# A change to a kernel

A Trainium2 kernel in Tile. Each change is traced through the code before it is run; then its result is given, and at the end why.

## The inputs

From the reference program:

~~~python
D_MODEL = 2048
BATCH = 1
SEQ = 256
DEPTH = 1
MIX_WIDTH = D_MODEL
MLA_WIDTH = D_MODEL // 2
HGRN_WIDTH = MIX_WIDTH - MLA_WIDTH
MLA_HEADS = 8
MLA_V_DIM = MLA_WIDTH // MLA_HEADS
MLA_NOPE_DIM = 128
MLA_ROPE_DIM = 64
MLA_Q_RANK = D_MODEL // 4
MLA_KV_RANK = D_MODEL // 8
ROPE_BASE = 10000.0
Q_BLOCK = 128
HGRN_HEADS = 8
HGRN_KEY_DIM = 128
HGRN_VAL_DIM = HGRN_WIDTH // HGRN_HEADS
HGRN_QK_WIDTH = HGRN_HEADS * HGRN_KEY_DIM
HGRN_CHUNK = 64
D_FF = 4 * D_MODEL
NORM_EPS = 1e-6
N_MOD = 6
IN_WIDTH = MLA_Q_RANK + MLA_KV_RANK + MLA_ROPE_DIM + 3 * HGRN_QK_WIDTH + 2 * HGRN_WIDTH
GRID_W = 64
WIN_R = 8
WIN_C = 16
ATTN_HEADS = 8
HEAD_DIM = 128
D_ATTN = ATTN_HEADS * HEAD_DIM
D_CONV = D_MODEL // 2
CONV_WIDTH = 31
CONV_PAD = CONV_WIDTH // 2
D_FF_2 = -(-8 * D_MODEL // (3 * 256)) * 256
EPS = 1e-6
IN_SPLITS = [D_ATTN, D_ATTN, D_ATTN, D_CONV, D_CONV, D_MODEL, D_MODEL]
N_IN = sum(IN_SPLITS)
_drawn_inputs = setup_inputs
def setup_inputs(seed=0):
    out = dict(first_inputs(seed))
    for name, value in second_inputs(seed + 1).items():
        if name != "x":
            out[name + "_2"] = value
    return out
def setup_inputs(seed=0):
    import zlib
    import numpy as np
    out = dict(_drawn_inputs(seed))
    spreads = {}
    factors = {'post_mix_g': 2.77,
     'pre_mlp_g': 2.831,
     'post_mlp_g': 2.819,
     'q_norm_g': 8.0,
     'kv_norm_g': 5.683,
     'hgrn_norm_g': 12.739,
     'hgrn_lb_logits_fwd': 3.093,
     'hgrn_lb_logits_bwd': 3.414,
     'rpb_2': 2.677,
     'conv_ln_b_2': 3.74,
     'b_dw_2': 2.782}
    for name, (base, spread) in spreads.items():
        noise = np.random.default_rng([zlib.crc32(name.encode()), seed]).standard_normal(out[name].shape)
        drawn = base * np.exp(spread * noise) if base else spread * noise
        out[name] = __import__('jax').numpy.asarray(drawn.astype(out[name].dtype))
    for name, factor in factors.items():
        out[name] = (out[name] * factor).astype(out[name].dtype)
    return out
~~~

## The kernel

This version passes the check below. Parts that the changes do not touch are left out, as marked.

~~~python
from contextlib import ExitStack
import numpy as np
import concourse.bass as bass
import concourse.tile as tile
from concourse import mybir
from concourse._compat import with_exitstack
F32 = mybir.dt.float32
F32R = mybir.dt.float32r
U8 = mybir.dt.uint8
I32 = mybir.dt.int32
AF = mybir.ActivationFunctionType
ALU = mybir.AluOpType
AX = mybir.AxisListType
PSUM = bass.MemoryType.PSUM
P = 128
D = 2048
S = 256
KD = D // P
EPS = 1e-6
HEADS = 8
ROPE = 64
MLA_SCALE = 192.0 ** -0.5
NAT_SCALE = 128.0 ** -0.5
# ... lines 24 to 33 stand in the diff
_o = 0
for _n, _w in _LAYOUT:
# ... lines 36 to 38 left out
class Slots:
    def __init__(self, pool, n, dtype, name):
        self.free = [pool.tile([P, 1024], dtype, name=f"{name}{i}") for i in range(n)]
    def get(self, n=1):
        got, self.free = self.free[:n], self.free[n:]
        assert len(got) == n
        return got
    def put(self, *tiles):
        self.free.extend(tiles)
class Split:
    def __init__(self, hi, lo):
        self.hi, self.lo = hi, lo
    def at(self, k, a=0, n=S):
        c = (k % 4) * S + a
        return self.hi[k // 4][:, c:c + n], self.lo[k // 4][:, c:c + n]
    def bank(self, k, n=2):
        c = (k % 4) * S
        return tuple(t[k // 4][:, c:c + n * S].rearrange("p (k t) -> p k t", t=S)
                     for t in (self.hi, self.lo))
@with_exitstack
def body(ctx: ExitStack, tc: tile.TileContext, A: dict, out: bass.AP):
    nc = tc.nc
    pe, act, dve, sp = nc.tensor, nc.scalar, nc.vector, nc.sync
# ... lines 62 to 67 stand in the diff
    def nm(s):
        uid[0] += 1
        return f"{s}_{uid[0]}"
    def tmp(dtype=F32):
        return sm.tile([P, 512], dtype, tag="t", name=nm("t"), bufs=5)
    def stat(n=16):
        return sm.tile([P, 16], F32, tag="st", name=nm("st"), bufs=16)[:, :n]
    def bank():
        return mm.tile([P, 512], F32, tag="mm", name=nm("mm"))
    def axbank():
        return aux.tile([P, 512], F32, tag="aux", name=nm("aux"))
    RA = [ra_pool.tile([P, 1024], F32R, name=f"RA{i}") for i in range(8)]
    pk = const.tile([P, NPACK], F32, name="pk")
    sp.dma_start(pk, A["pack"])
    def col(name, i=0, n=None):
        a, b = OFF[name]
        return pk[:, a + i:(b if n is None else a + i + n)]
    ident = col("ident")
    ones = const.tile([P, P], F32, name="ones")
    dve.memset(ones, 1.0)
    eps = const.tile([P, 1], F32, name="eps")
    dve.memset(eps, EPS)
    cond = const.tile([P, KD, 32], F32, name="cond")
# ... lines 91 to 127 stand in the diff
        pe.matmul(ps, lhs[0], rhs[0], start=False, stop=stop, skip_group_check=skip)
    def unit_act(h, kpairs, srcs, evac, n=512, order="ab"):
        ps = [bank(), bank()]
        last = len(kpairs) - 1
        def one(i, w, half):
            for kk in range(2):
                k = 2 * kpairs[i] + kk
                mm3(ps[half][:, :n], h.at(k, half * P, P),
                    tuple(t[:, kk * n:(kk + 1) * n] for t in w),
                    i == 0 and kk == 0, i == last and kk == 1)
        if order == "ab":
            for i, src in enumerate(srcs):
                w = wload(src, 2 * n)
                for half in range(2):
                    one(i, w, half)
            for half in range(2):
                evac(half, ps[half][:, :n])
        else:
            ws = []
            for i, src in enumerate(srcs):
                ws.append(wload(src, 2 * n))
                one(i, ws[i], 0)
            evac(0, ps[0][:, :n])
            for i in range(len(srcs)):
                one(i, ws[i], 1)
            evac(1, ps[1][:, :n])
    def unit_wst(h, kpairs, srcs, evac):
        ps = [bank(), bank()]
        last = len(kpairs) - 1
        for i, src in enumerate(srcs):
# ... lines 158 to 172 left out
        unit_act(h, kpairs, srcs, ev, order="a_b")
# ... lines 174 to 186 left out
        act.activation(r, ss, AF.Sqrt, bias=eps, scale=1.0 / n)
        dve.reciprocal(r, r)
        return r
    def total(parts):
        s = stat(1)
        dve.tensor_reduce(s, parts, AX.X, ALU.add)
# ... lines 193 to 199 stand in the diff
            for kk in range(2):
                k = 2 * kp + kk
                w = raw[:, kk * 512:kk * 512 + 512]
                if on_pe:
                    c = 32 * (k % 4)
                    pe.matmul(ps[c:c + 32, :], cond[:, k, :], w, start=k < 4, stop=k >= 12,
                              skip_group_check=True)
                elif k == 0:
                    dve.tensor_scalar_mul(acc, w, cond[:, k, 0:1])
                else:
# ... lines 210 to 215 stand in the diff
            pe.matmul(cs[:, c:c + 1], acc[:, c * P:(c + 1) * P], ones[:, 0:1],
                      start=True, stop=True)
        m = mod[part][:, 4 * g:4 * g + 4]
        dve.tensor_add(m, cs[:, 0:4], col("bmod", 16 * part + 4 * g, 4))
        gain = {1: "pre_mix", 4: "pre_mlp", 2: "post_mix", 5: "post_mlp"}.get(part)
        if gain is not None:
            dve.scalar_tensor_tensor(m, m, 1.0 if part in (1, 4) else 0.0,
                                     col(gain, 4 * g, 4), ALU.add, ALU.mult)
# ... lines 224 to 237 stand in the diff
        j = tmp()
        if acc:
            dve.tensor_add(y, y, ps)
            act.activation(j, y, AF.Square, accum_out=ss[:, c:c + 1])
            dve.tensor_mul(y, y, gg)
# ... lines 243 to 283 stand in the diff
        nm_ = stat(2)
        dve.tensor_scalar_mul(nm_, mx, -scale)
        p = tmp().rearrange("p (b k) -> p b k", k=S)
        sums = stat(2)
        for b in range(2):
            act.activation(p[:, b], s[:, b], AF.Exp, bias=nm_[:, b:b + 1], scale=scale,
                           accum_out=sums[:, b:b + 1])
# ... lines 291 to 297 left out
        pt = tmp().rearrange("p (k q) -> p k q", q=S)
        act.copy(pt, pt_ps)
        o = axbank()[:, :S]
        for kt in range(2):
            pe.matmul(o, v[:, kt * 512 + vcols:kt * 512 + vcols + P], pt[:, kt],
# ... lines 303 to 322 stand in the diff
                           accum_out=ssx[half][:, j:j + 1])
        r = rstd_of(total(ssx[half]), D)
        for j in range(2):
            dve.tensor_scalar_mul(xs[half][j], xs[half][j], r)
    for c in range(8):
        ps = axbank()
        for j in range(2):
            for half in range(2):
# ... lines 331 to 338 stand in the diff
    dve.tensor_copy(pos, pos_i)
    cosn = const.tile([P, 2, 32], F32, name="cosn")
# ... lines 341 to 345 left out
    for mult in (2048.0, 1.0):
        dve.tensor_scalar(trn, ang, float(1.0 / (2.0 * np.pi * mult)), MAGIC, ALU.mult, ALU.add)
        dve.tensor_scalar_sub(trn, trn, MAGIC)
        for part in TWO_PI_PARTS:
# ... lines 350 to 359 left out
    lb = const.tile([P, 16], F32, name="lb")
# ... lines 361 to 368 left out
    dve.tensor_scalar(oml, lb, -1.0, 1.0, ALU.mult, ALU.add)
    masks = const.tile([P, 7, P], U8, name="masks")
    for a, n in ((0, 4), (4, 3)):
        t = tmp(I32)[:, :n * P].rearrange("p (l t) -> p l t", t=P)
        sp.dma_start(t, A["masks"][:, a:a + n])
# ... lines 374 to 393 stand in the diff
                if g == 0:
                    act.copy(dst, ps)
                else:
# ... lines 397 to 407 stand in the diff
        return bass.AP(tensor=base.tensor, offset=base.offset,
                       ap=[list(base.ap[0])] + [d for d in dims if d[1] > 1])
# ... lines 410 to 412 left out
        return bass.AP(tensor=base.tensor, offset=base.offset,
                       ap=[list(base.ap[0])] + [d for d in dims if d[1] > 1])
    def gla(g):
        q, ff, fb, v = acc[4 * g:4 * g + 4]
        KS, KP, QS, QP = K2[:, 0], K2[:, 1], Q2[:, 0], Q2[:, 1]
# ... lines 418 to 426 left out
        yield
        for hp in range(2):
            ps = axbank().rearrange("p (h b t) -> p h b t", h=2, b=2)
            for h in range(2):
                for b in range(2):
# ... lines 432 to 438 stand in the diff
        yield
        for lev in range(7):
# ... lines 441 to 445 left out
            for hp in range(2):
                ps = axbank().rearrange("p (h b t) -> p h b t", h=2, b=2)
                for h in range(2):
                    for b in range(2):
                        a = (2 * hp + h) * S + b * P
# ... lines 451 to 457 stand in the diff
                return t.rearrange("p (n u i) -> p n u i", u=2, i=B)
            def tot(t, u):
                return vw(t)[:, :, u, 0:1].broadcast_to([P, 512 // B, B])
            dve.tensor_mul(vw(QP)[:, :, 1], vw(QP)[:, :, 1], tot(ff, 0))
            dve.tensor_mul(vw(KS)[:, :, 0], vw(KS)[:, :, 0], tot(ff, 1))
            dve.tensor_mul(vw(QS)[:, :, 0], vw(QS)[:, :, 0], tot(fb, 1))
            dve.tensor_mul(vw(KP)[:, :, 1], vw(KP)[:, :, 1], tot(fb, 0))
            if B < 64:
                for t in (ff, fb):
# ... lines 467 to 488 stand in the diff
            dve.tensor_reduce(ssq, sq.rearrange("p (h e) -> p h e", e=P), AX.X, ALU.add)
            r = rstd_of(ssq, P)
            for h in range(4):
# ... lines 492 to 500 stand in the diff
        for half in range(2):
            t = tok[half]
            j = tmp()
            ss = stat(1)
            act.activation(j[:, :width], t, AF.Square, accum_out=ss)
            r = rstd_of(ss, width)
# ... lines 507 to 520 left out
    def rope(dst1, dst2, x1, x2, cs, sn, n):
        t = tmp()
        shape = "p (h r) -> p h r"
        ta = t[:, :n].rearrange(shape, r=32)
        tb = t[:, 256:256 + n].rearrange(shape, r=32)
# ... lines 526 to 528 left out
        tc_ = u[:, :n].rearrange(shape, r=32)
        td = u[:, 256:256 + n].rearrange(shape, r=32)
        dve.tensor_mul(tc_, x1, sn)
        dve.tensor_mul(td, x2, cs)
        dve.tensor_sub(dst1, ta, tb)
# ... lines 534 to 551 stand in the diff
            x = kvl[:, b * 512 + 256:b * 512 + 320]
            for rep in range(2):
                if rep == 0:
                    rope(kr[:, b, 0:32].unsqueeze(1), kr[:, b, 32:64].unsqueeze(1),
                         x[:, 0:32].unsqueeze(1), x[:, 32:64].unsqueeze(1),
                         cosn[:, b].unsqueeze(1), sinn[:, b].unsqueeze(1), 32)
                else:
                    dve.tensor_copy(kr[:, b, 64:128], kr[:, b, 0:64])
        ps = axbank()
# ... lines 561 to 595 stand in the diff
                for b in range(2):
                    a = b * 512 + (2 * j + c) * P
# ... lines 598 to 630 stand in the diff
            for c in range(2):
                for b in range(2):
                    a = b * 512 + (2 * j + c) * P
                    pe.transpose(ps[:, c * S + b * P:c * S + b * P + P], hg[g][:, a:a + P], ident)
            hi, lo = hT.bank(8 + 4 * g + 2 * j)
            split(hi, lo, ps.rearrange("p (c t) -> p c t", t=S))
    for h in range(HEADS):
# ... lines 638 to 640 left out
        for b in range(2):
            pe.matmul(s[:, b], lat["qn"][h // 4][:, hc + b * P:hc + b * P + P],
                      lat["kn"][h // 4][:, hc:hc + S], start=True, stop=False)
            qa = (h // 2) * S + b * P
            pe.matmul(s[:, b], lat["qrT"][r0:r0 + ROPE, qa:qa + P], krT[r0:r0 + ROPE, :],
# ... lines 646 to 678 stand in the diff
                    y = chunk(Y[half], c)
                    if first:
                        act.copy(y, ps)
                    else:
                        dve.tensor_add(y, y, ps)
                unit_act(f, range(nkp), [w[c, kp0 + i] for i in range(nkp)], ev)
            return
        ws = {}
        ss = [stat(4), stat(4)]
        for half in range(2):
            for c in range(4):
                ps = bank()
                for i in range(nkp):
                    if half == 0:
                        ws[c, i] = wload(w[c, kp0 + i])
                    for kk in range(2):
                        k = 2 * i + kk
                        mm3(ps, f.at(k, half * P, P),
# ... lines 697 to 705 stand in the diff
        def ev(j, ps):
            r = tmp().rearrange("p (c t) -> p c t", t=S)
            act.activation(r, ps, AF.Relu)
            hi, lo = dst.bank(k0 + 2 * j)
            act.activation(hi, r, AF.Square)
            dve.tensor_mul(r, r, r)
            dve.tensor_sub(lo, r, hi.bitcast(F32))
        srcs = [A["w_up"][c, kp] for kp in range(8)]
        if first:
# ... lines 715 to 721 stand in the diff
            if n:
                for i in range(n):
                    up(c + i, sets[gi % 2], 4 * i, c + i == 0)
            if prev is not None:
# ... lines 726 to 738 stand in the diff
    Vt = [ma.tile([P, 1024], F32, name=f"V{i}") for i in range(2)]
# ... lines 740 to 746 stand in the diff
                 lambda half, ps, c=c: act.copy(Vt[c][:, half * 512:half * 512 + 512], ps),
# ... lines 748 to 754 stand in the diff
    dve.memset(zpad[:, :, 0:pad], 0.0)
    dve.memset(zpad[:, :, pad + S:], 0.0)
    for c in range(2):
        sg, = fs.get()
# ... lines 759 to 767 left out
    def conv():
# ... lines 769 to 779 left out
        ps = axbank()[:, :S]
# ... lines 781 to 786 left out
        ps = axbank()[:, :S]
# ... lines 788 to 798 left out
        act.activation(rs_, ps, AF.Sqrt, bias=eps, scale=1.0 / 1024)
        dve.reciprocal(rs_, rs_)
        for i in range(2):
            c3 = cv[i].rearrange("p (c t) -> p c t", t=S)
            dve.tensor_mul(c3, c3, rs_.unsqueeze(1).broadcast_to([P, 4, S]))
            for j in range(4):
                ct = 4 * i + j
                a = cv[i][:, j * S:(j + 1) * S]
                act.activation(a, a, AF.Silu, scale=col("ln_g", ct, 1), bias=col("ln_b", ct, 1))
            for j in range(2):
                hi, lo = cvT.bank(4 * i + 2 * j)
                split(hi, lo, cv[i][:, j * 512:j * 512 + 512].rearrange("p (c t) -> p c t", t=S))
# ... lines 811 to 829 stand in the diff
            pe.matmul(s_ps[:, b], qt[h // 4][:, hc + b * P:hc + b * P + P],
                      kt_[h // 4][:, hc:hc + S], start=True, stop=True)
        s = tmp().rearrange("p (b k) -> p b k", k=S)
        sp.dma_start(s, A["bias"][h])
        dve.scalar_tensor_tensor(s, s_ps, NAT_SCALE, s, ALU.mult, ALU.add)
# ... lines 835 to 849 stand in the diff
        def ev_g(j, ps, c=c):
# ... lines 851 to 857 stand in the diff
            a = sga[c][:, j * 512:j * 512 + 512].rearrange("p (c t) -> p c t", t=S)
            dve.tensor_mul(a, a, ps)
        def ev_c(j, ps, c=c):
            a = sga[c][:, j * 512:j * 512 + 512].rearrange("p (c t) -> p c t", t=S)
            b = sgb[c][:, j * 512:j * 512 + 512].rearrange("p (c t) -> p c t", t=S)
            dve.tensor_mul(b, b, ps)
            dve.tensor_add(a, a, b)
            hi, lo = mgT.bank(4 * c + 2 * j)
            split(hi, lo, a)
        unit_wst(atT, range(4), [A["w_attn_o_2"][c, kp] for kp in range(4)], ev_a)
        unit_wst(cvT, range(4), [A["w_conv_o_2"][c, kp] for kp in range(4)], ev_c)
# ... lines 869 to 882 stand in the diff
        gt, = gslots.get()
        def ev_g(j, ps):
            act.activation(gt[:, j * 512:j * 512 + 512].rearrange("p (c t) -> p c t", t=S),
                           ps, AF.Silu)
        def ev_u(j, ps):
            a = gt[:, j * 512:j * 512 + 512].rearrange("p (c t) -> p c t", t=S)
            dve.tensor_mul(a, a, ps)
            hi, lo = dst.bank(k0 + 2 * j)
            split(hi, lo, a)
        for c_, ev in ((c, ev_g), (11 + c, ev_u)):
            srcs = [A["w_gate_up_2"][c_, kp] for kp in range(8)]
            if first:
                unit_act_T(hF, range(8), srcs, ev)
# ... lines 896 to 903 stand in the diff
    w = w.reshape(K // 256, 2, P, N // n, n).transpose(3, 0, 2, 1, 4)
    return np.ascontiguousarray(w).reshape(N // n, K // 256, P, 2 * n)
def _cols(v):
    return v.reshape(-1, P).T
# ... lines 908 to 928 left out
def _layout(v):
    w_in = v["w_in"][0]
    o = np.cumsum([0, 512, 256, 64, 1024, 1024, 1024, 1024, 1024])
    col = lambda i, a=0, n=None: np.arange(o[i] + a, o[i + 1] if n is None else o[i] + a + n)
# ... lines 933 to 939 left out
    lbl = np.concatenate([v["hgrn_lb_logits_fwd"].reshape(2, HEADS, P),
                          v["hgrn_lb_logits_bwd"].reshape(2, HEADS, P)], axis=1)
    pack = {
        "ident": np.eye(P, dtype=np.float32),
        "c": _cols(v["c"][0]),
# ... lines 945 to 952 stand in the diff
        "b_dw": _cols(v["b_dw_2"][0]),
        "ln_g": _cols(v["conv_ln_g_2"][0]), "ln_b": _cols(v["conv_ln_b_2"][0]),
        "inv_freq": np.broadcast_to(_inv_freq(), (P, 32)),
    }
    w_kv = np.concatenate([w_in[:, 512:768], w_in[:, 768:832]], axis=1)
    return {
        "x": v["x"][0],
        "positions": np.ascontiguousarray(v["positions"][0].reshape(2, P).T),
# ... lines 961 to 966 stand in the diff
        "w_uq": _tiles(v["w_uq"][0][:, np.concatenate([uq[:, :128].ravel(), uq[:, 128:].ravel()])]),
        "w_ukv": _tiles(v["w_ukv"][0][:, np.concatenate([ukv[:, :128].ravel(),
                                                         ukv[:, 128:].ravel()])]),
        "w_out": _tiles(v["w_out"][0]),
        "w_up": _tiles(v["w_up"][0]),
        "w_down": _tiles(v["w_down"][0]),
# ... lines 973 to 976 left out
        "w_out_2": _tiles(v["w_out_2"][0]),
        "w_gate_up_2": _tiles(v["w_gate_up_2"][0]),
        "w_down_2": _tiles(v["w_down_2"][0]),
    }
def kernel(**inputs):
# ... lines 982 to 986 left out
    for name, a in laid.items():
        a = np.ascontiguousarray(a)
        arrays[f"in_{name}_dram"] = a
        aps[name] = nc.dram_tensor(f"in_{name}_dram", a.shape, mybir.dt.from_np(a.dtype),
                                   kind="ExternalInput").ap()
# ... lines 992 to 996 left out
~~~

## The check

Each version is built for the chip and then run in the instruction-level simulator with its race detector on. The run must end, and the outputs must be finite and agree with the reference within bounds. A version can fail by a data race, a semaphore race, a deadlock, NaN or inf, wrong values, a read of memory that it has not written, or a refusal by the build. The simulator fills memory that was never written with NaN and refuses most reads of bytes that still belong to an earlier tile. Tile gives a tile its slot at its first write; tiles of one tag take their slots in the order in which the code first writes them, while other ready work may be reordered; a deadlock over slots is found when the kernel is built.

## Change 1, to the kernel above

~~~diff
--- before.py
+++ after.py
@@ -24,10 +24,14 @@
 TAPS = 31
 MAGIC = 12582912.0
 TWO_PI_PARTS = (6.25, 0.03125, 0.0019340515136719, 1.2556659146e-06)
+MOD_ON_PE = {(1, 0), (0, 0), (0, 1), (0, 2), (0, 3), 2}
+MOD_RATE = 1.3
+GLA_RATE = 0.65
+CONV_RATE = 0.4
 _LAYOUT = [
     ("ident", 128), ("c", 16), ("bmod", 96), ("pre_mix", 16), ("pre_mlp", 16),
-    ("post_mix", 16), ("post_mlp", 16), ("mix_pre2", 16), ("mix_post2", 16),
-    ("ffn_pre2", 16), ("ffn_post2", 16), ("q_g", 4), ("kv_g", 2), ("lb", 32),
+    ("post_mix", 16), ("post_mlp", 16), ("mix_pre2", 16),
+    ("ffn_pre2", 16), ("q_g", 4), ("kv_g", 2), ("lb", 32),
     ("w_dw", 8 * TAPS), ("b_dw", 8), ("ln_g", 8), ("ln_b", 8), ("inv_freq", 32),
 ]
 OFF = {}
@@ -62,6 +66,8 @@
     const = ctx.enter_context(tc.tile_pool(name="const", bufs=1))
     ra_pool = ctx.enter_context(tc.tile_pool(name="ra", bufs=1))
     sm = ctx.enter_context(tc.tile_pool(name="sm", bufs=1))
+    wp = ctx.enter_context(tc.tile_pool(name="wp", bufs=1))
+    dram = ctx.enter_context(tc.tile_pool(name="dram", bufs=1, space=bass.MemoryType.DRAM))
     mm = ctx.enter_context(tc.tile_pool(name="mm", bufs=4, space=PSUM))
     aux = ctx.enter_context(tc.tile_pool(name="aux", bufs=4, space=PSUM))
     uid = [0]
@@ -91,37 +97,50 @@
     dve.memset(cond, 0.0)
     act.activation(cond[:, :, 0:1], col("c").unsqueeze(2), AF.Silu)
     mod = [const.tile([P, KD], F32, name=f"mod{i}") for i in range(6)]
-    WP = {}
-    def open_weights(stack, raw, parts):
+    BASE = {"raw": 4, "hi": 4, "lo": 4}
+    more = {"pool": None, "raw": 0, "hi": 0, "lo": 0}
+    turn = {"raw": 0, "hi": 0, "lo": 0}
+    def more_weights(stack, raw, parts):
         pool = stack.enter_context(
-            tc.tile_pool(name=nm("wp"), bufs=1, reuse_waits="tile"))
-        WP.update(pool=pool, raw=raw, parts=parts)
+            tc.tile_pool(name=nm("wpx"), bufs=1, reuse_waits="tile"))
+        more.update(pool=pool, raw=raw, hi=parts, lo=parts)
+        stack.callback(lambda: more.update(pool=None, raw=0, hi=0, lo=0))
+    def wtile(kind, dtype):
+        i = turn[kind] % (BASE[kind] + more[kind])
+        turn[kind] += 1
+        if i < BASE[kind]:
+            return wp.tile([P, 1024], dtype, tag=kind, name=nm(kind), bufs=BASE[kind])
+        return more["pool"].tile([P, 1024], dtype, tag=kind, name=nm(kind), bufs=more[kind])
     def wraw(src, n=1024):
-        t = WP["pool"].tile([P, 1024], F32, tag="raw", name=nm("raw"), bufs=WP["raw"])
+        t = wtile("raw", F32)
         sp.dma_start(t[:, :n], src)
         return t
     def wload(src, n=1024):
         raw = wraw(src, n)
-        hi = WP["pool"].tile([P, 1024], F32R, tag="hi", name=nm("hi"), bufs=WP["parts"])
-        lo = WP["pool"].tile([P, 1024], F32R, tag="lo", name=nm("lo"), bufs=WP["parts"])
+        hi, lo = wtile("hi", F32R), wtile("lo", F32R)
         act.copy(hi[:, :n], raw[:, :n])
         dve.tensor_sub(lo[:, :n], raw[:, :n], hi[:, :n].bitcast(F32))
         background()
         return hi, lo
     bg = []
-    bg_rate = [1.0, 0.0]
+    def add_background(gen, rate):
+        job = [gen, rate, 0.0]
+        bg.append(job)
+        return job
     def background():
-        bg_rate[1] += bg_rate[0]
-        while bg and bg_rate[1] >= 1.0:
-            bg_rate[1] -= 1.0
-            if next(bg[0], "end") == "end":
-                bg.pop(0)
-        if not bg:
-            bg_rate[1] = 0.0
-    def drain_background(n=0):
-        while len(bg) > n:
-            if next(bg[0], "end") == "end":
-                bg.pop(0)
+        for job in list(bg):
+            job[2] += job[1]
+            while job[2] >= 1.0 and job in bg:
+                job[2] -= 1.0
+                if next(job[0], "end") == "end":
+                    bg.remove(job)
+    def finish_background(job):
+        while job in bg:
+            if next(job[0], "end") == "end":
+                bg.remove(job)
+    def chain(*gens):
+        for g in gens:
+            yield from g
     def mm3(ps, lhs, rhs, start, stop, skip=False):
         pe.matmul(ps, lhs[1], rhs[0], start=start, stop=False, skip_group_check=skip)
         pe.matmul(ps, lhs[0], rhs[1], start=False, stop=False, skip_group_check=skip)
@@ -193,7 +212,7 @@
         return s
     def mod_group(part, g, on_pe=True):
         src = A["w_mod"]
-        acc = sm.tile([P, 512], F32, tag="mod", name=nm("mod"), bufs=2)
+        acc = None if on_pe else sm.tile([P, 512], F32, tag="mod", name=nm("mod"), bufs=1)
         ps = axbank() if on_pe else None
         for kp in range(8):
             raw = wraw(src[part, g, kp])
@@ -210,6 +229,7 @@
                     dve.scalar_tensor_tensor(acc, w, cond[:, k, 0:1], acc, ALU.mult, ALU.add)
             yield
         if on_pe:
+            acc = tmp()
             act.copy(acc, ps)
         cs = axbank()
         for c in range(4):
@@ -224,14 +244,17 @@
     def mod_part(part, on_pe):
         for g in range(4):
             yield from mod_group(part, g, on_pe)
+    def rows_from(src, slots):
+        for j in range(2):
+            sp.dma_start(slots[j], src[j * 1024:(j + 1) * 1024].partition_broadcast(P))
     def rows_of(cols, slots):
-        for c in range(4):
-            ps = axbank()
-            for j in range(4):
-                d = sm.tile([P, P], F32, tag="diag", name=nm("diag"), bufs=2)
-                dve.tensor_scalar_mul(d, ident, cols[:, 4 * c + j:4 * c + j + 1])
-                pe.matmul(ps[:, j * P:(j + 1) * P], ones, d, start=True, stop=True)
-            act.copy(slots[c // 2][:, (c % 2) * 512:(c % 2) * 512 + 512], ps)
+        ps = axbank()
+        pe.transpose(ps[:KD, :P], cols, ident)
+        t = tmp()
+        act.copy(t[:KD, :P], ps[:KD, :P])
+        row = dram.tile([D], F32, name=nm("row"))
+        sp.dma_start(row.rearrange("(k p) -> k p", p=P), t[:KD, :P])
+        rows_from(row, slots)
     def chunk(tiles, c):
         return tiles[c // 2][:, (c % 2) * 512:(c % 2) * 512 + 512]
     def finish_chunk(ps, y, gg, ss, c, acc=False):
@@ -243,41 +266,53 @@
         else:
             act.activation(j, ps, AF.Square, accum_out=ss[:, c:c + 1])
             dve.tensor_mul(y, ps, gg)
-    def boundary(half, ys, ss, X, hT=None, G=None, Sh=None):
+    def load_x(src, half):
+        xs = []
+        for c in range(4):
+            t = late.tile([P, 512], F32, tag="x", name=nm("x"), bufs=4)
+            sp.dma_start(t, src[half * P:(half + 1) * P, c * 512:c * 512 + 512])
+            xs.append(t)
+        return xs
+    def boundary(half, ys, ss, x_src, x_dst, hT=None, G=None, Sh=None):
+        xs = load_x(x_src, half)
         r = rstd_of(total(ss), D)
         ss2 = stat(4)
         for c in range(4):
-            y, x = chunk(ys, c), chunk(X, c)
-            dve.scalar_tensor_tensor(x, y, r, x, ALU.mult, ALU.add)
-            if hT is None:
-                sp.dma_start(out[half * P:(half + 1) * P, c * 512:c * 512 + 512], x)
-            else:
-                act.activation(y, x, AF.Square, accum_out=ss2[:, c:c + 1])
+            y = chunk(ys, c)
+            dve.scalar_tensor_tensor(y, y, r, xs[c], ALU.mult, ALU.add)
+            sp.dma_start(x_dst[half * P:(half + 1) * P, c * 512:c * 512 + 512], y)
+            if hT is not None:
+                act.activation(xs[c], y, AF.Square, accum_out=ss2[:, c:c + 1])
         if hT is None:
             return
         r2 = rstd_of(total(ss2), D)
         for c in range(4):
-            y, x = chunk(ys, c), chunk(X, c)
-            dve.tensor_scalar_mul(y, x, r2)
+            y, xn = chunk(ys, c), tmp()
+            dve.tensor_scalar_mul(xn, y, r2)
             ps = axbank()
             for j in range(4):
-                pe.transpose(ps[:, j * P:(j + 1) * P], y[:, j * P:(j + 1) * P], ident)
-            for j in range(4):
-                k = 4 * c + j
-                hi, lo = hT.at(k, half * P, P)
-                p = ps[:, j * P:(j + 1) * P]
-                if Sh is None:
-                    act.activation(hi, p, AF.Copy, scale=G[:, k:k + 1])
-                    dve.scalar_tensor_tensor(lo, p, G[:, k:k + 1], hi.bitcast(F32),
-                                             ALU.mult, ALU.subtract)
-                else:
-                    affine_split(hi, lo, p, G[:, k:k + 1], Sh[:, k:k + 1])
-    def affine_split(hi, lo, src, g, s):
-        n = src.shape[-1]
-        act.activation(hi, src, AF.Identity, scale=g, bias=s)
-        t = sm.tile([P, S], F32, tag="aff", name=nm("aff"), bufs=2)[:, :n]
-        dve.tensor_scalar(t, src, g, s, ALU.mult, ALU.add)
-        dve.tensor_sub(lo, t, hi.bitcast(F32))
+                pe.transpose(ps[:, j * P:(j + 1) * P], xn[:, j * P:(j + 1) * P], ident)
+            hi, lo = (t.rearrange("p (k t) -> p k t", t=S)[:, :, half * P:half * P + P]
+                      for t in (hT.hi[c], hT.lo[c]))
+            affine_split(hi, lo, ps.rearrange("p (k t) -> p k t", t=P), G, Sh, 4 * c)
+    def affine_split(hi, lo, src, G, Sh, k0):
+        n, w = src.shape[1:]
+        t = None
+        if Sh is not None:
+            t = tmp()[:, :n * w].rearrange("p (k t) -> p k t", t=w)
+        for i in range(n):
+            g = G[:, k0 + i:k0 + i + 1]
+            if Sh is None:
+                act.activation(hi[:, i], src[:, i], AF.Copy, scale=g)
+                dve.scalar_tensor_tensor(lo[:, i], src[:, i], g, hi[:, i].bitcast(F32),
+                                         ALU.mult, ALU.subtract)
+            else:
+                act.activation(hi[:, i], src[:, i], AF.Identity, scale=g,
+                               bias=Sh[:, k0 + i:k0 + i + 1])
+                act.activation(t[:, i], src[:, i], AF.Identity, scale=g,
+                               bias=Sh[:, k0 + i:k0 + i + 1])
+        if Sh is not None:
+            dve.tensor_sub(lo, t, hi.bitcast(F32))
     def attend(s, v, vcols, hi, lo, scale):
         mx = stat(2)
         dve.tensor_reduce(mx, s, AX.X, ALU.max)
@@ -303,20 +338,30 @@
                       start=kt == 0, stop=kt == 1)
         split(hi, lo, o)
     m1 = ExitStack()
-    arena = m1.enter_context(tc.tile_pool(name="m1", bufs=1, side="right"))
-    K2 = arena.tile([P, 2, 1024], F32, name="K2")
-    Q2 = arena.tile([P, 2, 1024], F32, name="Q2")
-    A2 = arena.tile([P, 4, 2, 2, P], F32, name="A2")
-    fs = Slots(arena, 14, F32, "F")
-    rs = Slots(arena, 3, F32R, "R")
-    open_weights(m1, 4, 5)
+    att = Slots(m1.enter_context(tc.tile_pool(name="att", bufs=1, side="right")), 8, F32, "E")
+    fs = Slots(m1.enter_context(tc.tile_pool(name="fs", bufs=1, side="right")), 8, F32, "F")
+    ph = ExitStack()
+    more_weights(ph, 4, 3)
+    hT = Split(RA[:4], RA[4:])
+    xnT = [None] * 4
+    def prepare(g):
+        for part in (1, 0):
+            yield from mod_group(part, g, (part, g) in MOD_ON_PE)
+        hi, lo = hT.bank(4 * g, 4)
+        src = xnT[g].rearrange("p (k t) -> p k t", t=S)
+        for a in (0, 2):
+            affine_split(hi[:, a:a + 2], lo[:, a:a + 2], src[:, a:a + 2], mod[1], mod[0],
+                         4 * g + a)
+    first = prepare(0)
+    for _ in range(6):
+        next(first)
     x_in = A["x"]
-    xs = [fs.get(2), fs.get(2)]
+    xs = [att.get(2), att.get(2)]
     ssx = [stat(2), stat(2)]
     for half in range(2):
         for j in range(2):
             sp.dma_start(xs[half][j], x_in[half * P:(half + 1) * P, j * 1024:(j + 1) * 1024])
-    xnT = fs.get(4)
+    xnT[:] = att.get(4)
     for half in range(2):
         for j in range(2):
             act.activation(xnT[2 * half + j], xs[half][j], AF.Square,
@@ -331,8 +376,8 @@
                 k = 2 * c + j
                 pe.transpose(ps[:, j * S + half * P:j * S + half * P + P],
                              xs[half][k // 8][:, (k % 8) * P:(k % 8 + 1) * P], ident)
-        dve.tensor_copy(xnT[c // 2][:, (c % 2) * 512:(c % 2) * 512 + 512], ps)
-    fs.put(*xs[0], *xs[1])
+        act.copy(xnT[c // 2][:, (c % 2) * 512:(c % 2) * 512 + 512], ps)
+    att.put(*xs[0], *xs[1])
     pos_i = const.tile([P, 2], I32, name="pos_i")
     sp.dma_start(pos_i, A["positions"])
     pos = const.tile([P, 2], F32, name="pos")
@@ -374,20 +419,16 @@
         dve.tensor_copy(masks[:, a:a + n], t)
     ng_row = const.tile([P, P], F32, name="ng_row")
     sp.dma_start(ng_row, A["hgrn_norm_g"].partition_broadcast(P))
-    hT = Split(RA[:4], RA[4:])
     w_in = A["w_in"]
-    acc = [None] * 8
+    acc = fs.get(8)
+    job = add_background(first, 0.0)
     for g in range(4):
-        for part in (1, 0):
-            for _ in mod_group(part, g):
-                pass
-        for k in range(4 * g, 4 * g + 4):
-            hi, lo = hT.at(k)
-            affine_split(hi, lo, xnT[g][:, (k % 4) * S:(k % 4 + 1) * S],
-                         mod[1][:, k:k + 1], mod[0][:, k:k + 1])
+        finish_background(job)
+        if g < 3:
+            job = add_background(prepare(g + 1), 1.0)
+        else:
+            job = add_background(mod_part(2, 2 in MOD_ON_PE), MOD_RATE)
         for c in range(8):
-            if g == 0:
-                acc[c], = fs.get() if len(fs.free) else (None,)
             def ev(j, ps, c=c):
                 dst = acc[c][:, j * 512:j * 512 + 512]
                 ps = ps if len(ps.shape) == 2 else ps.rearrange("p c t -> p (c t)")
@@ -397,11 +438,15 @@
                     dve.tensor_add(dst, dst, ps)
             kps = [2 * g, 2 * g + 1]
             (unit_act if c % 4 == 3 else unit_wst)(hT, kps, [w_in[c, kp] for kp in kps], ev)
-    fs.put(*xnT)
-    bg_rate[0] = 1.4
-    bg.extend(mod_part(p, True) for p in (2, 4, 3))
-    hg = [None, None]
-    rec = [None, None]
+    att.put(*xnT)
+    gate_a = job
+    ph.close()
+    tl = m1.enter_context(tc.tile_pool(name="tl", bufs=1, side="right", reuse_waits="tile"))
+    K2 = tl.tile([P, 2, 1024], F32, name="K2")
+    Q2 = tl.tile([P, 2, 1024], F32, name="Q2")
+    A2 = tl.tile([P, 4, 2, P], F32, name="A2")
+    hg = [tl.tile([P, 1024], F32, name=f"hg{g}") for g in range(2)]
+    rs = Slots(tl, 3, F32R, "R")
     def combined(t, B):
         base = t[:, 0]
         dims = [[2 * B, 1024 // (2 * B)], [1024 + B, 2], [1, B]]
@@ -432,7 +477,7 @@
                     a = (2 * hp + h) * S + b * P
                     pe.matmul(ps[:, h, b], QP[:, a:a + P], q[:, a:a + P], start=True, stop=True)
             for b in range(2):
-                dve.tensor_mul(A2[:, 2 * hp:2 * hp + 2, b, b], ps[:, :, b],
+                dve.tensor_mul(A2[:, 2 * hp:2 * hp + 2, b], ps[:, :, b],
                                ident.unsqueeze(1).broadcast_to([P, 2, P]))
         dve.tensor_mul(QP, q, ff)
         dve.tensor_mul(QS, q, fb)
@@ -451,7 +496,7 @@
                         pe.matmul(ps[:, h, b], KC[:, a:a + P], combined_block(Q2, a, B),
                                   start=True, stop=True)
                 for b in range(2):
-                    dve.copy_predicated(A2[:, 2 * hp:2 * hp + 2, b, b],
+                    dve.copy_predicated(A2[:, 2 * hp:2 * hp + 2, b],
                                         masks[:, lev].unsqueeze(1).broadcast_to([P, 2, P]),
                                         ps[:, :, b])
             def vw(t):
@@ -467,22 +512,27 @@
                     w = vw(t)
                     dve.tensor_mul(w[:, :, 0, 0:1], w[:, :, 0, 0:1], w[:, :, 1, 0:1])
             yield
+        off = []
         for hp in range(2):
-            ps = axbank().rearrange("p (h b t) -> p h b t", h=2, b=2)
+            ps = axbank()
             for h in range(2):
-                a = (2 * hp + h) * S
-                pe.matmul(ps[:, h, 0], KS[:, a:a + P], QP[:, a + P:a + S], start=True, stop=True)
-                pe.matmul(ps[:, h, 1], KP[:, a + P:a + S], QS[:, a:a + P], start=True, stop=True)
-            act.copy(A2[:, 2 * hp:2 * hp + 2, 0, 1], ps[:, :, 0])
-            act.copy(A2[:, 2 * hp:2 * hp + 2, 1, 0], ps[:, :, 1])
-        yield
+                a, c = (2 * hp + h) * S, h * S
+                pe.matmul(ps[:, c:c + P], KS[:, a:a + P], QP[:, a + P:a + S],
+                          start=True, stop=True)
+                pe.matmul(ps[:, c + P:c + S], KP[:, a + P:a + S], QS[:, a:a + P],
+                          start=True, stop=True)
+            off.append(tmp())
+            act.copy(off[hp], ps)
         for tb in range(2):
             ps = axbank()
             for h in range(4):
-                for sb in range(2):
-                    pe.matmul(ps[:, h * P:(h + 1) * P], A2[:, h, sb, tb],
-                              v[:, sb * 512 + h * P:sb * 512 + (h + 1) * P],
-                              start=sb == 0, stop=sb == 1)
+                o = ps[:, h * P:(h + 1) * P]
+                a = (h % 2) * S + (0 if tb else P)
+                pe.matmul(o, off[h // 2][:, a:a + P],
+                          v[:, (1 - tb) * 512 + h * P:(1 - tb) * 512 + (h + 1) * P],
+                          start=True, stop=False)
+                pe.matmul(o, A2[:, h, tb], v[:, tb * 512 + h * P:tb * 512 + (h + 1) * P],
+                          start=False, stop=True)
             sq = tmp()
             act.activation(sq, ps, AF.Square)
             ssq = stat(4)
@@ -492,9 +542,7 @@
                 w = hg[g][:, tb * 512 + h * P:tb * 512 + (h + 1) * P]
                 dve.scalar_tensor_tensor(w, ps[:, h * P:(h + 1) * P], r[:, h:h + 1], w,
                                          ALU.mult, ALU.mult)
-            if tb == 1:
-                fs.put(q, ff, fb, v)
-            yield
+        yield
     lat = {}
     def norm_T(tok, width, gname, hi, lo):
         n = width // P
@@ -534,18 +582,15 @@
         dve.tensor_add(dst2, tc_, td)
     krT = const.tile([P, S], F32, name="krT")
     def tail():
-        ql, = fs.get()
-        kvl, = fs.get()
+        ql, kvl = att.get(2)
         def ev_q(half, ps):
             act.copy(ql[:, half * 512:half * 512 + 512], ps)
         def ev_kv(half, ps):
             act.copy(kvl[:, half * 512:half * 512 + 320], ps)
         unit_act(hT, range(8), [w_in[8, kp] for kp in range(8)], ev_q)
-        yield
-        qhi, qlo, kvs = rs.get(3)
+        lat["r"] = qhi, qlo, kvs = rs.get(3)
         norm_T([ql[:, :512], ql[:, 512:]], 512, "q_g", qhi, qlo)
         unit_act(hT, range(8), [A["w_in_kv"][kp] for kp in range(8)], ev_kv, n=320)
-        yield
         norm_T([kvl[:, :256], kvl[:, 512:768]], 256, "kv_g", kvs[:, :512], kvs[:, 512:])
         kr = tmp().rearrange("p (b r) -> p b r", b=2)
         for b in range(2):
@@ -561,35 +606,32 @@
         for b in range(2):
             pe.transpose(ps[:, b * P:(b + 1) * P], kr[:, b, 0:P], ident)
         act.copy(krT, ps[:, :S])
-        fs.put(ql, kvl)
-        for g in range(2):
-            hg[g], = fs.get()
-            def ev_hg(half, ps, g=g):
-                w = hg[g][:, half * 512:half * 512 + 512]
-                act.activation(w, ps, AF.Silu)
-                w = w.rearrange("p (h e) -> p h e", e=P)
-                dve.tensor_mul(w, w, ng_row.unsqueeze(1).broadcast_to([P, 4, P]))
-            unit_act(hT, range(8), [w_in[9 + g, kp] for kp in range(8)], ev_hg)
-            yield
+        att.put(ql, kvl)
+    def tail_hg(g):
+        def ev_hg(half, ps):
+            w = hg[g][:, half * 512:half * 512 + 512]
+            act.activation(w, ps, AF.Silu)
+            w = w.rearrange("p (h e) -> p h e", e=P)
+            dve.tensor_mul(w, w, ng_row.unsqueeze(1).broadcast_to([P, 4, P]))
+        unit_act(hT, range(8), [w_in[9 + g, kp] for kp in range(8)], ev_hg)
+    def up_latents():
+        qhi, qlo, kvs = lat["r"]
         qs = Split([qhi], [qlo])
         kvsp = Split([kvs[:, :512]], [kvs[:, 512:]])
-        lat["qn"], lat["kn"] = fs.get(2), fs.get(2)
-        lat["v"] = fs.get(2)
+        lat["qn"], lat["kn"], lat["v"] = att.get(2), att.get(2), att.get(2)
         for c in range(2):
             unit_wst(qs, range(2), [A["w_uq"][c, kp] for kp in range(2)],
                      lambda j, ps, c=c: act.copy(lat["qn"][c][:, j * 512:j * 512 + 512],
                                                  ps.rearrange("p c t -> p (c t)")))
-            yield
-        qr, = fs.get()
+        qr, = att.get()
         unit_act(qs, range(2), [A["w_uq"][2, kp] for kp in range(2)],
                  lambda half, ps: act.copy(qr[:, half * 512:half * 512 + 512], ps))
-        yield
         for b in range(2):
             x = qr[:, b * 512:b * 512 + 512].rearrange("p (h r) -> p h r", r=ROPE)
             cs = cosn[:, b].unsqueeze(1).broadcast_to([P, HEADS, 32])
             sn = sinn[:, b].unsqueeze(1).broadcast_to([P, HEADS, 32])
             rope(x[:, :, 0:32], x[:, :, 32:64], x[:, :, 0:32], x[:, :, 32:64], cs, sn, 256)
-        qrT, = fs.get()
+        qrT, = att.get()
         for j in range(2):
             ps = axbank()
             for c in range(2):
@@ -598,33 +640,23 @@
                     pe.transpose(ps[:, c * S + b * P:c * S + b * P + P], qr[:, a:a + P], ident)
             act.copy(qrT[:, j * 512:j * 512 + 512], ps)
         lat["qrT"] = qrT
-        fs.put(qr)
+        att.put(qr)
         for c in range(2):
             unit_wst(kvsp, range(1), [A["w_ukv"][c, 0]],
                      lambda j, ps, c=c: act.copy(lat["kn"][c][:, j * 512:j * 512 + 512],
                                                  ps.rearrange("p c t -> p (c t)")))
-            yield
         for c in range(2):
             unit_act(kvsp, range(1), [A["w_ukv"][2 + c, 0]],
                      lambda half, ps, c=c: act.copy(lat["v"][c][:, half * 512:half * 512 + 512],
                                                     ps))
-            yield
-    def chain(*gens):
-        for g in gens:
-            yield from g
-    t_gen = tail()
-    g_gen = chain(gla(0), gla(1))
-    for _ in range(4):
-        next(t_gen)
-        for _ in range(3):
-            next(g_gen)
-    t_done = g_done = False
-    while not (t_done and g_done):
-        if not t_done:
-            t_done = next(t_gen, "end") == "end"
-        for _ in range(2):
-            if not g_done:
-                g_done = next(g_gen, "end") == "end"
+    rec = add_background(chain(gla(0), gla(1)), GLA_RATE)
+    tail_hg(0)
+    tail()
+    tail_hg(1)
+    up_latents()
+    finish_background(rec)
+    late_mod = add_background(chain(mod_part(4, 4 in MOD_ON_PE), mod_part(3, 3 in MOD_ON_PE)),
+                              MOD_RATE)
     for g in range(2):
         for j in range(2):
             ps = axbank()
@@ -646,33 +678,34 @@
                       start=False, stop=True)
         hi, lo = hT.at(h)
         attend(s, lat["v"][h // 4], (h % 4) * P, hi, lo, MLA_SCALE)
-    drain_background()
     m1.close()
-    late = ctx.enter_context(tc.tile_pool(name="late", bufs=1, reuse_waits="tile"))
+    late = ctx.enter_context(
+        tc.tile_pool(name="late", bufs=1, side="right", reuse_waits="tile"))
     RB = [late.tile([P, 1024], F32R, name=f"RB{i}") for i in range(8)]
-    X = [[late.tile([P, 1024], F32, name=f"X{h}{j}") for j in range(2)] for h in range(2)]
+    x_mid = [dram.tile([S, D], F32, name=f"x{i}") for i in range(3)]
     ph = ExitStack()
-    open_weights(ph, 3, 8)
+    more_weights(ph, 2, 4)
     arena = ph.enter_context(tc.tile_pool(name="f1", bufs=1, side="right", reuse_waits="tile"))
     fs = Slots(arena, 6, F32, "Y")
     Y = [fs.get(2), fs.get(2)]
     GG = fs.get(2)
-    for half in range(2):
-        for j in range(2):
-            sp.dma_start(X[half][j], x_in[half * P:(half + 1) * P, j * 1024:(j + 1) * 1024])
+    finish_background(gate_a)
     rows_of(mod[2], GG)
-    def projection_out(w, h, korder, hT_next, G, Sh):
+    def projection_out(w, h, korder, x_src, x_dst, hT_next, G, Sh, before=None):
         ss = [stat(4), stat(4)]
         for c in range(4):
             def ev(half, ps, c=c):
                 finish_chunk(ps, chunk(Y[half], c), chunk(GG, c), ss[half], c)
                 if c == 3:
-                    boundary(half, Y[half], ss[half], X[half], hT_next, G, Sh)
+                    if half == 0 and before is not None:
+                        before()
+                    boundary(half, Y[half], ss[half], x_src, x_dst, hT_next, G, Sh)
             unit_act(h, korder, [w[c, kp] for kp in korder], ev,
                      order="a_b" if c == 3 else "ab")
     hF = Split(RB[:4], RB[4:])
-    projection_out(A["w_out"], hT, [4, 5, 6, 7, 0, 1, 2, 3], hF, mod[4], mod[3])
-    def down(w, f, kp0, nkp, first, last, hT_next=None, G=None):
+    projection_out(A["w_out"], hT, [4, 5, 6, 7, 0, 1, 2, 3], x_in, x_mid[0], hF, mod[4], mod[3],
+                   before=lambda: finish_background(late_mod))
+    def down(w, f, kp0, nkp, first, last, bound):
         if not last:
             for c in range(4):
                 def ev(half, ps, c=c):
@@ -697,9 +730,8 @@
                             tuple(t[:, kk * 512:(kk + 1) * 512] for t in ws[c, i]),
                             k == 0, k == 2 * nkp - 1)
                 finish_chunk(ps, chunk(Y[half], c), chunk(GG, c), ss[half], c, acc=True)
-            boundary(half, Y[half], ss[half], X[half], hT_next, G)
-    bg_rate[0] = 0.5
-    bg.append(mod_part(5, False))
+            boundary(half, Y[half], ss[half], *bound)
+    gate_m = add_background(mod_part(5, False), 0.5)
     sets = [Split(RA[0:2], RA[2:4]), Split(RA[4:6], RA[6:8])]
     ngroup = [2] * 7 + [1, 1]
     def up1(c, dst, k0, first):
@@ -715,7 +747,7 @@
             unit_act_T(hF, range(8), srcs, ev)
         else:
             unit_wst(hF, range(8), srcs, ev)
-    def ffn(ngroup, up, w_down, hT_next, G):
+    def ffn(ngroup, up, w_down, bound, before_last):
         c = 0
         prev = None
         for gi, n in enumerate(ngroup + [0]):
@@ -726,13 +758,14 @@
                 pg, pc, pn = prev
                 last = pg == len(ngroup) - 1
                 if last:
-                    drain_background()
-                    last_gain()
-                down(w_down, sets[pg % 2], 2 * pc, 2 * pn, pg == 0, last, hT_next, G)
+                    before_last()
+                down(w_down, sets[pg % 2], 2 * pc, 2 * pn, pg == 0, last, bound)
             prev = (gi, c, n)
             c += n
-    last_gain = lambda: rows_of(mod[5], GG)
-    ffn(ngroup, up1, A["w_down"], hF, col("mix_pre2"))
+    def gain_m():
+        finish_background(gate_m)
+        rows_of(mod[5], GG)
+    ffn(ngroup, up1, A["w_down"], (x_mid[0], x_mid[1], hF, col("mix_pre2")), gain_m)
     ph.close()
     mx = ExitStack()
     ma = mx.enter_context(tc.tile_pool(name="m2a", bufs=1, side="right", reuse_waits="tile"))
@@ -740,7 +773,7 @@
     zpad = ma.tile([P, 8, S + TAPS - 1], F32, name="zpad")
     cv = [ma.tile([P, 1024], F32, name=f"cv{i}") for i in range(2)]
     ph = ExitStack()
-    open_weights(ph, 2, 8)
+    more_weights(ph, 0, 4)
     w2 = A["w_in_2"]
     for c in range(2):
         unit_act(hF, range(8), [w2[4 + c, kp] for kp in range(8)],
@@ -748,7 +781,6 @@
                  order="a_b" if c == 0 else "ab")
     ph.close()
     ph = ExitStack()
-    open_weights(ph, 3, 3)
     mb = ph.enter_context(tc.tile_pool(name="m2b", bufs=1, side="right", reuse_waits="tile"))
     fs = Slots(mb, 9, F32, "M")
     pad = (TAPS - 1) // 2
@@ -811,19 +843,18 @@
             yield
     atT = Split(RA[0:2], RA[2:4])
     cvT = Split(RA[4:6], RA[6:8])
-    conv_gen = conv()
-    def step_conv(n):
-        for _ in range(n):
-            if next(conv_gen, "end") == "end":
-                return
+    conv_job = add_background(conv(), CONV_RATE)
     qt, kt_ = fs.get(2), fs.get(2)
     for dst, c0 in ((qt, 0), (kt_, 2)):
         for c in range(2):
             unit_wst(hF, range(8), [w2[c0 + c, kp] for kp in range(8)],
                      lambda j, ps, dst=dst, c=c: act.copy(dst[c][:, j * 512:j * 512 + 512],
                                                           ps.rearrange("p c t -> p (c t)")))
-            step_conv(4)
-    def nat(h):
+    def nat():
+        for h in range(HEADS):
+            nat_head(h)
+            yield
+    def nat_head(h):
         s_ps = axbank().rearrange("p (b k) -> p b k", k=S)
         hc = (h % 4) * S
         for b in range(2):
@@ -835,15 +866,13 @@
         hi, lo = atT.at(h)
         attend(s, Vt[h // 4], (h % 4) * P, hi, lo, 1.0)
     sga = fs.get(4)
-    sgb = None
+    nat_job = add_background(nat(), 0.3)
     for c in range(4):
         def ev_g(j, ps, c=c):
             act.activation(sga[c][:, j * 512:j * 512 + 512].rearrange("p (c t) -> p c t", t=S),
                            ps, AF.Sigmoid)
         unit_wst(hF, range(8), [w2[10 + c, kp] for kp in range(8)], ev_g)
-        nat(2 * c)
-        nat(2 * c + 1)
-        step_conv(8)
+    finish_background(nat_job)
     fs.put(*qt, *kt_)
     sgb = fs.get(4)
     for c in range(4):
@@ -851,7 +880,7 @@
             act.activation(sgb[c][:, j * 512:j * 512 + 512].rearrange("p (c t) -> p c t", t=S),
                            ps, AF.Sigmoid)
         unit_wst(hF, range(8), [w2[14 + c, kp] for kp in range(8)], ev_g)
-        step_conv(1000)
+    finish_background(conv_job)
     mgT = Split(RB[:4], RB[4:])
     for c in range(4):
         def ev_a(j, ps, c=c):
@@ -869,14 +898,14 @@
     ph.close()
     mx.close()
     ph = ExitStack()
-    open_weights(ph, 2, 8)
+    more_weights(ph, 1, 4)
     arena = ph.enter_context(tc.tile_pool(name="f2", bufs=1, side="right", reuse_waits="tile"))
     fs = Slots(arena, 7, F32, "Y")
     Y = [fs.get(2), fs.get(2)]
     GG = fs.get(2)
-    rows_of(col("mix_post2"), GG)
+    rows_from(A["mix_post_g_2"], GG)
     hF = Split(RA[:4], RA[4:])
-    projection_out(A["w_out_2"], mgT, range(8), hF, col("ffn_pre2"), None)
+    projection_out(A["w_out_2"], mgT, range(8), x_mid[1], x_mid[2], hF, col("ffn_pre2"), None)
     sets = [Split(RB[0:2], RB[2:4]), Split(RB[4:6], RB[6:8])]
     gslots = fs
     def up2(c, dst, k0, first):
@@ -896,8 +925,8 @@
             else:
                 unit_wst(hF, range(8), srcs, ev)
         gslots.put(gt)
-    last_gain = lambda: rows_of(col("ffn_post2"), GG)
-    ffn([2] * 5 + [1], up2, A["w_down_2"], None, None)
+    ffn([2] * 5 + [1], up2, A["w_down_2"], (x_mid[2], out),
+        lambda: rows_from(A["ffn_post_g_2"], GG))
     ph.close()
 def _tiles(w, n=512):
     K, N = w.shape
@@ -945,8 +974,7 @@
         "bmod": _cols(v["b_mod"][0]),
         "pre_mix": _cols(v["pre_mix_g"][0]), "post_mix": _cols(v["post_mix_g"][0]),
         "pre_mlp": _cols(v["pre_mlp_g"][0]), "post_mlp": _cols(v["post_mlp_g"][0]),
-        "mix_pre2": _cols(v["mix_pre_g_2"][0]), "mix_post2": _cols(v["mix_post_g_2"][0]),
-        "ffn_pre2": _cols(v["ffn_pre_g_2"][0]), "ffn_post2": _cols(v["ffn_post_g_2"][0]),
+        "mix_pre2": _cols(v["mix_pre_g_2"][0]), "ffn_pre2": _cols(v["ffn_pre_g_2"][0]),
         "q_g": _cols(v["q_norm_g"][0]), "kv_g": _cols(v["kv_norm_g"][0]),
         "lb": lbl.transpose(2, 0, 1).reshape(P, 32),
         "w_dw": v["w_dw_2"][0].reshape(TAPS, 8, P).transpose(2, 1, 0).reshape(P, 8 * TAPS),
@@ -961,6 +989,8 @@
         "pack": np.ascontiguousarray(np.concatenate([pack[n] for n, _ in _LAYOUT], axis=1)),
         "masks": _level_masks(),
         "hgrn_norm_g": v["hgrn_norm_g"][0],
+        "mix_post_g_2": v["mix_post_g_2"][0],
+        "ffn_post_g_2": v["ffn_post_g_2"][0],
         "w_mod": np.ascontiguousarray(w_mod).reshape(6, 4, 8, P, 1024),
         "w_in": _tiles(w_in[:, np.concatenate(order)]),
         "w_in_kv": _tiles(w_kv, 320)[0],
~~~

### Trace

1. The hunks in order.
- Constants and layout: new `MOD_ON_PE` and rates; two gains leave `pack`.
- Pools: `wp` (SBUF) and `dram`.
- Weights: `wtile` rotates over base and extra slots; the background becomes a list of `[gen, rate, credit]` jobs.
- `mod_group`: tag `mod` has one buffer, and the PE path copies into `tmp()`.
- `rows_of`: transpose, DRAM bounce, broadcast.
- `boundary`, `load_x`: the residual lives in DRAM `x_mid`; tag `x` has 4 buffers. `affine_split` is batched.
- m1: `att`, `fs`, `ph`, `prepare`; later `tl` with K2, Q2, A2, `hg`, `rs`.
- `gla`: A2 loses its off-diagonal blocks, `off` lives in `tmp()`, and yields are removed.
- `tail`, `tail_hg`, `up_latents` become plain functions; `gla` runs as a background job.
- Late part: `projection_out`, `down`, `ffn`, conv and nat jobs, `rows_from` on two new inputs.

2. Weight slots. `order="a_b"` keeps eight hi and eight lo tiles. In f1 the modulus is 4+4 = 8, in the first m2 phase 4+4, and in f2 4+4. Eight consecutive values of `turn` modulo 8 visit each slot once, so nothing waits on a held tile. The last `down` of FFN 1 has nkp = 2, so 4*2 = 8 loads; FFN 2 is the same. The m1 phase has 7 until `ph.close()` and 4 after it, but every call printed there uses "ab". This closes.

3. Space in m1, in bytes: ra 32768, wp 49152, `t` 10240, `st` 1024, `mod` 2048, att 32768, fs 32768, wpx 10*4096 = 40960. The sum is 201728. Visible const tiles: pk has 678 floats = 2712, ones 512, cond 2048, mod 384, cos and sin 512, masks 896, ng_row 512, krT 1024, and lb, oml and small ones about 150, near 8750. The total is near 210480, against about 208 KiB = 212992, which the Trainium skill's SBUF page gives as usable. `tl` is 8192+8192+4096+8192+12288 = 40960, equal to wpx, which is closed first. f1 has late 40960, wpx 40960 and arena 24576, together 106496, the same as att+fs+wpx. It fits on what is visible; lines 341 to 345 may add a few small tiles.

4. Slots objects. `att` has 8: xs 4 and xnT 4; later ql and kvl 2, put back; then qn, kn, v 6, qr 7, qrT 8. `fs.get(8)` takes exactly 8. The asserts hold.

5. `rows_of`. `pe.transpose(ps[:KD, :P], cols, ident)` turns [128,16] into [16,128]; row k holds elements k*128 onward, and `"(k p) -> k p"` writes them in that order. `rows_from(row, slots)` reads the same tile after that write, a dependency Tile can track on a pool tile. `mod[2]` is complete because `finish_background(gate_a)` precedes it.

6. Split of the affine. `hT.bank(4 * g, 4)` covers columns 0 to 1024; slices a=0 and a=2 have n*w = 2*256 = 512, the size of `tmp()`. In `boundary`, four blocks of 128 make 512 as well. ScalarE reads the PSUM bank twice, and DVE subtracts from SBUF `t`; operands are legal. `prepare(0)` runs 6 steps early, all inside the first eight-step group, so `xnT[g]` is not read before `xnT[:] = att.get(4)`.

7. The residual. FFN 1 reads `x_mid[0]` and writes `x_mid[1]`; the second projection reads 1 and writes 2; FFN 2 reads 2 and writes `out`. Four `x` tiles per half are last used by the add or Square, so half 1 can take the slots. `before=` finishes `late_mod` ahead of the first `boundary` that reads mod[4] and mod[3]. This closes.

8. Shared tag `mod`, one buffer. `gate_a` is on the PE (`2` is in `MOD_ON_PE`), `late_mod` on DVE, and `gate_m` starts after `late_mod` is finished. Within a chain, groups are sequential. One accumulator is live at a time.

9. The `gla` job against `hg`. Previously `hg[1]` came from the fourth `tail` step, and the driver took three gla steps after each of the first four tail steps. Now the order is:
`rec = add_background(chain(gla(0), gla(1)), GLA_RATE)`, `tail_hg(0)`, `tail()`, `tail_hg(1)`, `up_latents()`.
Is every `hg[g]` traced as written before gla(g) reads it? The read is `w = hg[g][:, tb * 512 + h * P:...]`, with `dve.scalar_tensor_tensor(w, ps[...], r[:, h:h + 1], w, ...)`. It stands in the final block, before that generator's last yield.

10. Visible yields in one `gla`: one after the left-out setup, one after the diagonal pass, seven in `for lev in range(7)`, one at the end after both `tb` trips: 10. The diff removed the one after the off-diagonal copies and turned the per-`tb` yields into a single one. So `next` number 10 runs the final block of gla(0), number 11 enters gla(1), and number 20 runs the final block of gla(1).

11. Credits. `wload` calls `background()` once, adding 0.65. `tail_hg(0)` makes 8 loads: 5.2, so 5 steps, and then `ev_hg` writes `hg[0]`. Step 10 arrives at load 16 (10.4), inside `tail`; `hg[0]` is written by then. For g = 0 the suspicion closes.

12. For g = 1: `tail` makes 8 loads for `w_in[8]` and 8 for `w_in_kv`, so loads 9 to 24, ending at 15.6 and 15 steps. `tail_hg(1)` makes loads 25 to 32. Load 30 gives 19.5, 19 steps. Load 31 gives 20.15, hence step 20. Load 31 is the seventh of the eight in that `unit_act`.

13. With `order="ab"`, `evac(half, ...)` stands after the `for i, src in enumerate(srcs)` loop. The Silu of `ev_hg` into `hg[1]` is therefore traced after load 32, while the in-place multiply of gla(1) is traced during load 31. No printed line writes `hg[1]` earlier: it comes from `tl.tile(...)` with no memset. Tile orders accesses as they are traced, so the multiply has no producer to wait for; the later Silu becomes the overwriting access.

14. Could the count differ? Lines 418-426 and 441-445 are left out; a further yield there would move the final block of gla(1) to step 21 or later, and all 32 loads give only 20.8, which would be safe. The printed yields give 10, and the old driver's four rounds of three steps equal the old visible 12, which is consistent with nothing hidden. `gate_a` is a separate job with its own credit and does not change this one.

15. Consequence: the multiply reads `hg[1]` bytes that no instruction has written under that tile; they are unfilled or hold an earlier tile's data. Even if the run went on, the Silu would overwrite the product, and the second half of the HGRN heads would miss its recurrence factor.

16. Remaining jobs: conv and nat write `cvT` and `atT` in RA while `hF` is RB; `finish_background(nat_job)` precedes `fs.put(*qt, *kt_)`, and `finish_background(conv_job)` precedes the use of `cvT`. The inside of conv is left out.

17. Weighing: slots, space and DRAM routing close on what is shown. The finding in steps 12 and 13 is fixed by trace arithmetic and holds on every schedule, with the unseen lines of gla as the one reservation. The forecast is a read of `hg[1]` before its first write, met ahead of any wrong value.

Verdict before the run: it reads memory that it has not written, or goes out of bounds (chance of passing: 30 in 100).

### Result

The version read memory that it had not written, or went out of bounds.

~~~text
RuntimeError: Attempt to read data for sbuf tensor hg1_2582 (id: 358) accessed memory that's potentially conflicting with
  - hi_377_2478 (line 113, id: 341)
~~~

## Trying a fix

Steps 12 and 13 found this. Sbuf tensor hg1_2582 (id 358) is the read `hg[1]`; hi_377_2478 (line 113, id 341) is an earlier extra `hi` tile on bytes that the `tl` pool reuses. `tail_hg(1)` must be traced before step 20.

~~~diff
--- before.py
+++ after.py
@@ -652,6 +652,6 @@
     rec = add_background(chain(gla(0), gla(1)), GLA_RATE)
     tail_hg(0)
+    tail_hg(1)
     tail()
-    tail_hg(1)
     up_latents()
     finish_background(rec)
~~~

`hg[1]` is now written after load 16, when the job has made 10 steps. The multiply of gla(1) stays at step 20 in load 31, now inside `tail()`. Step 10 needs only `hg[0]`, written after load 8. Left-out yields could only delay either read. No tile or byte is added, and `hT` stays intact for `tail()`. The main risk is a second fault later, in the conv and nat jobs or the DRAM residual, which the stopped run never reached. Chance of passing: 74 in 100.

The patched version passed the check.

The pass bears out the order fault: with `tail_hg(1)` moved ahead of `tail()`, `hg[1]` is written before step 20. The patch cures it and keeps the background job at its rate. It gives up the latents' place between the two gates. Adding `gla(1)` as a job of its own after `tail_hg(1)` is another place to mend. The later jobs passed too; the patched version was not run on a chip.

## Why change 1 failed

The rule, from the code and the stated check: a tile must be written, in trace order, before it is read; the credits of a background job do not look at its inputs. The old driver's fourth `next(t_gen)` protected these lines, writing `hg[1]` before `gla(1)` began. A chip would be harmed (not run): the later Silu overwrites the product, so heads 4 to 7 lose their recurrence factor.

The trace in hindsight. The forecast was right. Steps 10, 12 and 13 decided it, and they hold. The space sums 201728, 40960 and 106496 also hold when recounted. Step 14 rested on left-out lines of `gla`; the result makes a further yield there unlikely, since 32 loads would then stop short of the final block. Step 15 left open whether the bytes were unfilled or an earlier tile's; the message settles it as an earlier tile's. The trace named no second fault, and the patched version's pass shows none.

To carry over. When a generator is advanced by a rate per load, count the loads up to each step that reads a tile another function writes, and compare with the load after which that write is traced, since evacuation follows the whole load loop.
